# A change to a kernel

A Trainium2 kernel in Tile. Each change is traced through the code before it is run; then its result is given, and at the end why.

## The inputs

From the reference program:

~~~python
D_MODEL = 1024
BATCH = 1
SEQ = 1024
DEPTH = 1
DEC_BATCH = 8
DEC_SEQ = 8
PAST_LEN = 2048
PAGE_SIZE = 128
N_HEADS = 8
Q_LORA = 384
KV_LORA = 256
NOPE_DIM = 128
ROPE_DIM = 64
V_DIM = D_MODEL // N_HEADS
D_CONV = D_MODEL
CONV_W = 3
D_FF = 4 * D_MODEL
Q_BLOCK = 128
ROPE_THETA = 10000.0
EPS = 1e-6
ATTN_SCALE = (NOPE_DIM + ROPE_DIM) ** -0.5
IN_SPLITS = (Q_LORA, Q_LORA + KV_LORA, Q_LORA + KV_LORA + ROPE_DIM,
             Q_LORA + KV_LORA + ROPE_DIM + D_CONV,
             Q_LORA + KV_LORA + ROPE_DIM + 2 * D_CONV,
             Q_LORA + KV_LORA + ROPE_DIM + 3 * D_CONV)
D_IN = Q_LORA + KV_LORA + ROPE_DIM + 3 * D_CONV + 2 * D_MODEL
kernel_name = "hybrid_mla_shortconv_adaln_decoder_step"
_drawn_inputs = setup_inputs
def setup_inputs(seed: int = 0) -> dict:
    key = jax.random.key(seed)
    ks = jax.random.split(key, 24)
    n_pages = PAST_LEN // PAGE_SIZE
    n_used = DEC_BATCH * n_pages
    n_pool = (n_used * 5) // 4
    f32 = jnp.float32
    nrm = lambda k, s, sc: jax.random.normal(k, s, f32) * sc
    page_table = jax.random.permutation(ks[0], n_pool)[:n_used].reshape(DEC_BATCH, n_pages).astype(jnp.int32)
    return {
        "x_prompt": nrm(ks[1], (BATCH, SEQ, D_MODEL), 1.0),
        "x_sample": nrm(ks[2], (DEC_BATCH, DEC_SEQ, D_MODEL), 1.0),
        "cache_ckv": nrm(ks[3], (DEPTH, n_pool, PAGE_SIZE, KV_LORA), 1.0),
        "cache_krope": nrm(ks[4], (DEPTH, n_pool, PAGE_SIZE, ROPE_DIM), 1.0),
        "state_conv": nrm(ks[5], (DEPTH, DEC_BATCH, CONV_W - 1, D_CONV), 0.5),
        "page_table": page_table,
        "c_prompt": nrm(ks[6], (BATCH, D_MODEL), 1.0),
        "c_sample": nrm(ks[7], (DEC_BATCH, D_MODEL), 1.0),
        "w_ada": nrm(ks[8], (DEPTH, D_MODEL, 6 * D_MODEL), 0.5 * D_MODEL ** -0.5),
        "b_ada": nrm(ks[9], (DEPTH, 6 * D_MODEL), 0.02),
        "g_attn": 1.0 + nrm(ks[10], (DEPTH, D_MODEL), 0.02),
        "w_in": nrm(ks[11], (DEPTH, D_MODEL, D_IN), D_MODEL ** -0.5),
        "g_q": 1.0 + nrm(ks[12], (DEPTH, Q_LORA), 0.02),
        "w_q_b": nrm(ks[13], (DEPTH, Q_LORA, N_HEADS * (NOPE_DIM + ROPE_DIM)), Q_LORA ** -0.5),
        "g_kv": 1.0 + nrm(ks[14], (DEPTH, KV_LORA), 0.02),
        "w_kv_b": nrm(ks[15], (DEPTH, KV_LORA, N_HEADS * (NOPE_DIM + V_DIM)), KV_LORA ** -0.5),
        "conv_w": nrm(ks[16], (DEPTH, CONV_W, D_CONV), CONV_W ** -0.5),
        "w_o": nrm(ks[17], (DEPTH, D_MODEL, D_MODEL), D_MODEL ** -0.5),
        "g_mlp": 1.0 + nrm(ks[18], (DEPTH, D_MODEL), 0.02),
        "w_1": nrm(ks[19], (DEPTH, D_MODEL, D_FF), D_MODEL ** -0.5),
        "w_2": nrm(ks[20], (DEPTH, D_FF, D_MODEL), D_FF ** -0.5),
        "g_final": 1.0 + nrm(ks[21], (D_MODEL,), 0.02),
    }
def setup_inputs(seed=0):
    import zlib
    import numpy as np
    out = dict(_drawn_inputs(seed))
    spreads = {}
    factors = {'cache_ckv': 8.0,
     'cache_krope': 8.0,
     'g_q': 8.0,
     'w_q_b': 3.474,
     'g_kv': 2.911,
     'g_mlp': 6.673,
     'g_final': 7.713,
     'state_conv': 2.679}
    for name, (base, spread) in spreads.items():
        noise = np.random.default_rng([zlib.crc32(name.encode()), seed]).standard_normal(out[name].shape)
        drawn = base * np.exp(spread * noise) if base else spread * noise
        out[name] = __import__('jax').numpy.asarray(drawn.astype(out[name].dtype))
    for name, factor in factors.items():
        out[name] = (out[name] * factor).astype(out[name].dtype)
    return out
~~~

## The kernel

This version passes the check below. Parts that the changes do not touch are left out, as marked.

~~~python
from contextlib import ExitStack
import concourse.bass as bass
import concourse.tile as tile
from concourse import mybir
from concourse._compat import with_exitstack
from concourse.masks import make_identity
F32 = mybir.dt.float32
F32R = mybir.dt.float32r
I32 = mybir.dt.int32
AF = mybir.ActivationFunctionType
ALU = mybir.AluOpType
AX = mybir.AxisListType
PSUM = bass.MemoryType.PSUM
DRAM = bass.MemoryType.DRAM
P = 128
D = 1024
KT = D // P
TP = 1024
NSEQ = 8
NTOK = 8
# ... lines 21 to 29 stand in the diff
FF = 4096
NPG = 16
PAST = 2048
NEWK = PAST + NS
EPS = 1e-6
SCALE = (128 + 64) ** -0.5
PG = 2
BK, BV = 3, 3
NB = 13
RQ, RD = 2.5, 3.8
C_GA, C_GM, C_GF, C_GQ, C_GKV, C_CW, C_BADA = 0, 8, 16, 24, 27, 29, 53
NCV = 101
@with_exitstack
def hybrid_step(ctx, tc, xT, cT, wada, cvec, win, wqbs, wqn, wqr, wuk, wuv, wukT, wo, w1, w2,
# ... lines 44 to 46 left out
    def pool(**k):
        if k.get("space") != DRAM:
            k["reuse_waits"] = "tile"
        return tc.tile_pool(**k)
    def scope():
        return ctx.enter_context(ExitStack())
    const = ctx.enter_context(pool(name="const", bufs=1))
    dram = ctx.enter_context(pool(name="dram", bufs=1, space=DRAM))
    def bc(ap, n):
        return ap.unsqueeze(len(ap.shape)).broadcast_to(list(ap.shape) + [n])
    def f(ap):
        return ap.bitcast(F32)
    def split(h, l, src, eng=None):
        nc.scalar.copy(h, src)
        (eng or nc.vector).tensor_tensor(l, src, f(h), ALU.subtract)
    def seqs(ap):
        return ap.rearrange("p (b t) -> p b t", t=NTOK)
    cv = const.tile([P, NCV], F32, name="cv")
    pcc = scope()
# ... lines 66 to 72 left out
    nc.vector.memset(f(ones), 1.0)
    epsq = const.tile([P, 1], F32, name="epsq")
    nc.vector.memset(epsq, EPS)
    mod = const.tile([P, 24, 2, 10], F32, name="mod")
    cl = cc.tile([P, KT, 64], F32R, name="cl")
    A1 = cc.tile([P, KT, 10], F32, name="A1")
    A2 = const.tile([P, KT, 10], F32, name="A2")
    ga_d = dram.tile([NH, P, T], F32, name="ga_d")
    gbc_d = dram.tile([NH, P, T], F32, name="gbc_d")
    qa_d = dram.tile([P, 3, TP], F32, name="qa_d")
# ... lines 83 to 89 stand in the diff
        h = wp.tile([P, 1024], F32R, name="wh", tag="wh")
        l = wp.tile([P, 1024], F32R, name="wl", tag="wl")
        split(h[:, :n], l[:, :n], raw[:, :n], eng)
        return h, l
    def ones_sum(ps, ssum, wk, n):
        sh = wk.tile([P, 364], F32R, name="ssh", tag="ssh")
        sl = wk.tile([P, 364], F32R, name="ssl", tag="ssl")
        split(sh[:, :n], sl[:, :n], ssum)
        nc.tensor.matmul(ps[:, :n], ones, sh[:, :n], start=True, stop=False)
        nc.tensor.matmul(ps[:, :n], ones, sl[:, :n], start=False, stop=True)
    def rsqrt(r, ps, wk, n, C):
        y = wk.tile([P, 364], F32, name="rsy", tag="rsy")
        t = wk.tile([P, 364], F32, name="rst", tag="rst")
        nc.scalar.activation(y[:, :n], ps[:, :n], AF.Ln, bias=epsq, scale=1.0 / C)
        nc.scalar.activation(y[:, :n], y[:, :n], AF.Exp, scale=-0.5)
        nc.scalar.activation(t[:, :n], y[:, :n], AF.Square)
        nc.vector.scalar_tensor_tensor(t[:, :n], ps[:, :n], C * EPS, t[:, :n], ALU.add, ALU.mult)
        nc.vector.tensor_scalar(t[:, :n], t[:, :n], -0.5 / C, 1.5, ALU.mult, ALU.add)
        nc.vector.tensor_tensor(r, y[:, :n], t[:, :n], ALU.mult)
    def ada_load(wp, blk, eng=None):
        hs = []
        for q in range(2):
            h, l = load_w(wp, wada[blk, :, q * 1024:(q + 1) * 1024], 1024, eng if q else None)
            hs.append((h.rearrange("p (k n) -> p k n", k=4), l.rearrange("p (k n) -> p k n", k=4)))
        return hs
    def ada_mm(wk, mm, hs):
        ps = mm()
# ... lines 117 to 123 left out
        lo = wk.tile([10, 256], F32, name="adl", tag="adl", bufs=1)
        md = wk.tile([10, 256], F32, name="adm", tag="adm", bufs=1)
        nc.scalar.copy(lo, ps[32:42, :256])
        nc.vector.tensor_tensor(md, ps[0:10, :256], lo, ALU.add)
        return md
    def ada_fin(mm, blk, md):
# ... lines 130 to 132 left out
        b = cv[:, C_BADA + 2 * blk:C_BADA + 2 * blk + 2]
        nc.vector.tensor_tensor(mod[:, blk], pt[:, :20].rearrange("p (s c) -> p s c", s=2), bc(b, 10), ALU.add)
    def mod_split(uh, ul, x, r, A, B, c0, n, t, wk, pl=False):
        e = min(c0 + n, TP) - c0
        w = t[:, :e]
        nc.vector.scalar_tensor_tensor(w, x[:, :e], A[:, 0:1], r[:, :e], ALU.mult, ALU.mult)
        if pl:
            nc.scalar.activation(w, w, AF.Identity, bias=B[:, 0:1])
            split(uh[:, :e], ul[:, :e], w, nc.gpsimd)
        else:
            nc.scalar.activation(uh[:, :e], w, AF.Identity, bias=B[:, 0:1])
            nc.vector.scalar_tensor_tensor(ul[:, :e], w, B[:, 0:1], f(uh[:, :e]), ALU.add, ALU.subtract)
        if c0 + n > TP:
            s = wk.tile([P, NS], F32, name="mss", tag="mss")
            tt = nc.gpsimd.tensor_tensor
            tt(s, x[:, e:n], r[:, e:n], ALU.mult)
            tt(seqs(s), seqs(s), bc(A[:, 1:9], NTOK), ALU.mult)
            tt(seqs(s), seqs(s), bc(B[:, 1:9], NTOK), ALU.add)
            nc.scalar.copy(uh[:, e:n], s)
            tt(ul[:, e:n], s, f(uh[:, e:n]), ALU.subtract)
    uh, ul = [], []
    def ch_of(t, c0, n):
        return t[c0] if isinstance(t, dict) else t[:, c0:c0 + n]
    def mmk(ps, n, w, c0, k):
        a, b = w[0][:, k * P:(k + 1) * P], w[1][:, k * P:(k + 1) * P]
        h, l = ch_of(uh[k], c0, n), ch_of(ul[k], c0, n)
# ... lines 159 to 161 left out
    def mm24(ps, n, w, c0):
        for k in range(KT):
            mmk(ps, n, w, c0, k)
    pb = scope()
    upool = pb.enter_context(pool(name="upool", bufs=1))
    for k in range(KT):
        uh.append(upool.tile([P, T], F32R, name=f"uh{k}"))
        ul.append(upool.tile([P, T], F32R, name=f"ul{k}"))
    psm = pb.enter_context(pool(name="psm", bufs=4, space=PSUM))
    psx = pb.enter_context(pool(name="psx", bufs=1, space=PSUM, side="right"))
    wp = pb.enter_context(pool(name="wp", bufs=3))
    wk = pb.enter_context(pool(name="wk", bufs=2))
    gw = pb.enter_context(pool(name="gw", bufs=1))
    pdc = scope()
    dc = pdc.enter_context(pool(name="dc", bufs=1, side="right"))
# ... lines 177 to 184 left out
    convs = wk.tile([P, NH, 9, 2], F32, name="convs", bufs=1)
# ... lines 186 to 196 left out
    ssum = gw.tile([P, T], F32, name="ssum", tag="bz")
# ... lines 198 to 208 left out
    def half(i):
        if i < 14:
            hl = hls[i % 3]
        else:
            hl = hls[0] if i == 14 else [gw.tile([P, 1024], F32R, name="w15", tag=t) for t in ("vb", "bz")]
# ... lines 214 to 217 left out
    def rms_cols(dst, pt, wk, parts, n, C):
        st = list(range(0, n - P, P)) + [n - P]
# ... lines 220 to 226 left out
        nc.scalar.activation(r, r, AF.Exp, scale=-0.5)
# ... lines 228 to 237 left out
    nc.scalar.activation(sg, cin, AF.Exp, scale=-1.0)
# ... lines 239 to 246 left out
    sq = gw.tile([P, T], F32, name="sq", tag="vb")
# ... lines 248 to 262 left out
        ps = aux(("S", "tp")[k % 2])
# ... lines 264 to 274 left out
        for w, acc in zip(wq, accs):
# ... lines 276 to 286 left out
        for c0, n in CH:
# ... lines 288 to 294 left out
    def low_tile(kind, j, w, acc=None):
# ... lines 296 to 299 left out
        for ci, (c0, n) in enumerate(CH):
# ... lines 301 to 306 left out
            else:
                sq = wka.tile([P, 364], F32, name="lsq", tag="lsq")
# ... lines 309 to 324 left out
    for c0, n in CH:
        ps = mm()
# ... lines 327 to 354 left out
    st = wk.tile([P, NH, NSEQ, 2], F32, name="st", bufs=1)
# ... lines 356 to 369 left out
    def queries():
# ... lines 371 to 385 left out
        cs = rs[:, 0].unsqueeze(1).broadcast_to([64, NH, 32])
# ... lines 387 to 389 left out
        tt = nc.gpsimd.tensor_tensor
# ... lines 391 to 399 left out
        def put(dst, ps):
            src = ps.rearrange("p (h j s t) -> p s j h t", h=NH, s=2, t=NTOK)
# ... lines 402 to 414 left out
        pl = [aux("o"), aux("o2")]
# ... lines 416 to 440 left out
    def load_k(j, s, g):
        raw = ds.tile([P, PG, 384], F32, name="kraw", tag="kraw", bufs=BK)
# ... lines 443 to 450 left out
    def load_v(j, s, g):
        raw = ds.tile([P, PG, CL], F32, name="nraw", tag="nraw", bufs=BV)
# ... lines 453 to 470 left out
    def decode():
# ... lines 472 to 480 left out
        def p_t(Pp, g):
# ... lines 482 to 485 left out
            PT = ds.tile([P, PG, 4, 64], F32R, name="PT", tag="PT", bufs=2)
            src = pt[:, :PG * P].rearrange("p (g s n) -> p g s n", g=PG, s=2)
# ... lines 488 to 492 left out
        for j in range(4):
# ... lines 494 to 520 left out
            src = pt[:64, :P].rearrange("p (s n) -> p s n", s=2)
# ... lines 522 to 529 left out
            for g in range(NG_):
                PT = PTn
# ... lines 532 to 551 left out
            for c in range(2):
                src = pt[:, c * P:(c + 1) * P].rearrange("p (s h t) -> p h s t", s=2, h=NH)
# ... lines 554 to 573 left out
    NV = TP + 2 + NSEQ * (NTOK + 2)
    NZ = NV - 2
    def tail(c0, n):
        return min(c0 + n, TP) - c0
    def gate_tile(hd, i, w, sh):
        if i == 0:
            sh["vb"] = gw.tile([P, NV], F32, name="vb", tag="vb")
            sh["z"] = gw.tile([P, NV], F32, name="z", tag="z")
            sh["cg"] = gw.tile([P, T], F32, name="cg", tag="cg")
# ... lines 583 to 587 left out
        if i == 2:
            sh["bz"] = gw.tile([P, T], F32, name="bz", tag="bz")
        bz = sh.get("bz")
        for c0, n in CH:
# ... lines 592 to 617 left out
    def dense(first):
# ... lines 619 to 624 left out
        nxt, pend, sh = first, None, {}
        for p, (hd, i) in enumerate(items):
# ... lines 627 to 633 left out
            else:
                if i == 0:
                    sh = {}
# ... lines 637 to 644 left out
        for _ in side:
# ... lines 646 to 661 left out
    def load_s(src, n, tag, bufs):
        raw = wpc.tile([P, 512], F32, name="raw", tag="raw", bufs=2)[:, :n]
# ... lines 664 to 673 left out
    def load_t(pl, src, j):
        h = pl.tile([P, TP], F32R, name=f"lh{j}")
        l = pl.tile([P, TP], F32R, name=f"ll{j}")
        for a in (slice(0, 512), slice(512, 1024)):
            raw = wpc.tile([P, 512], F32, name="raw", tag="raw", bufs=2)
# ... lines 679 to 696 left out
    for _ in dn:
# ... lines 698 to 721 left out
    HB = 512
# ... lines 723 to 730 left out
    def u_rope(hp, c0):
# ... lines 732 to 734 left out
        ps = mmc() if hp else psS.tile([P, 2, 512], F32, name="S", tag="S")[:, 0]
# ... lines 736 to 738 left out
        cs = slice(c0, c0 + HB)
        nc.scalar.copy(stk[0][:64, cs], q[:64])
        nc.vector.tensor_tensor(stk[0][64:, cs], q[:64], f(stk[0][:64, cs]), ALU.subtract)
        nc.scalar.copy(stk[1][64:, cs], q[64:])
        nc.vector.tensor_tensor(stk[1][:64, cs], q[64:], f(stk[1][64:, cs]), ALU.subtract)
    def u_v(hp, kb2):
        vh, vl = vs[hp, kb2] = [wc.tile([P, 2, 256], F32R, name=x_, tag=x_, bufs=6) for x_ in ("vh", "vl")]
        wvh, wvl = w_p[hp][1]
        ps = mmc()
        for u in range(2):
            ks = slice((2 * kb2 + u) * P, (2 * kb2 + u + 1) * P)
            i = 0
            for c in range(2):
                w = slice(c * 256, c * 256 + 256)
# ... lines 753 to 756 left out
        split(vh.rearrange("p a n -> p (a n)"), vl.rearrange("p a n -> p (a n)"), ps)
    def tpc():
        return psm2.tile([P, 4, P], F32, name="tp", tag="tp")
    def u_qk(hd, which, c0):
        if (which, c0) == (0, 0):
            qk[hd] = [wc.tile([P, TP], F32R, name=x_, tag=x_) for x_ in ("qh", "ql", "kh", "kl")]
        h, l = qk[hd][2 * which:2 * which + 2]
        ps = mmc() if hd or which == 0 else tpc().rearrange("p a n -> p (a n)")
        if which == 0:
# ... lines 766 to 768 left out
        cs = slice(c0, c0 + HB)
        split(h[:, cs], l[:, cs], ps)
# ... lines 771 to 774 left out
    def s_tile(hd, i):
# ... lines 776 to 780 left out
        q_ = slice(i * P, (i + 1) * P)
        S = psS.tile([P, 2, 512], F32, name="S", tag="S")
        for e in reversed(range(ne)):
            cs = slice(e * w, (e + 1) * w)
            o = S[:, e, :w]
            nc.tensor.matmul(o, qh[:, q_], kh[:, cs], start=True, stop=False)
            nc.tensor.matmul(o, qh[:, q_], kl[:, cs], start=False, stop=False)
            nc.tensor.matmul(o, ql[:, q_], kh[:, cs], start=False, stop=False)
            nc.tensor.matmul(o, stk[:, q_], khh[:, cs], start=False, stop=False)
            nc.tensor.matmul(o, stk[:, q_], kll[:, cs], start=False, stop=True)
        dg = S[:, ne - 1, w - P:w]
        nc.vector.tensor_tensor(dg, dg, tri, ALU.add)
# ... lines 793 to 796 left out
        Pt = wc.tile([P, TP], F32, name="Pt", tag="Pt", bufs=3)
        sm = wc.tile([P, 1], F32, name="sm", tag="sm", bufs=3)
        nc.scalar.activation(Pt[:, :n].rearrange("p (e w) -> p e w", e=ne), sv, AF.Exp,
                             bias=mx, scale=SCALE, accum_out=sm)
        rc = wc.tile([P, 1], F32, name="rc", tag="rc", bufs=3)
        nc.vector.reciprocal(rc, sm)
        nc.scalar.mul(Pt[:, :n], Pt[:, :n], rc)
        return Pt
    def t_tile(i, Pt, PT):
        u = i % 2
        for b0 in range(0, i + 1, 4):
            nb = min(4, i + 1 - b0)
            if b0 // 4 >= len(PT):
                PT.append([wc.tile([P, 4, 256], F32R, name=x_, tag=x_, bufs=3) for x_ in ("PTh", "PTl")])
# ... lines 811 to 814 left out
            dst = slice(u * P, (u + 1) * P)
            split(h[:, :nb, dst], l[:, :nb, dst], tp[:, :nb])
    def av(hd, m, PT):
        cs = slice(m * 256, (m + 1) * 256)
        ga = wc.tile([P, 256], F32, name="ga", tag="ga")
        gb = wc.tile([P, 256], F32, name="gb", tag="gb", bufs=1)
        nc.sync.dma_start(ga, ga_d[hd, :, cs])
        nc.sync.dma_start(gb, gbc_d[hd, :, cs])
        v_ = slice((hd % 2) * P, (hd % 2) * P + P)
        o = mmc()
        nk = 2 * m + 2
        for b in range(nk):
            c0 = 0 if b < nk - 1 else P
            h, l = (t[:, b % 4, c0:] for t in PT[b // 4])
            vh, vl = (t[:, b % 2, v_] for t in vs[hd // 2, b // 2])
            nc.tensor.matmul(o[:, c0:256], vh, h, start=(b == 0), stop=False)
            nc.tensor.matmul(o[:, c0:256], vl, h, start=False, stop=False)
            nc.tensor.matmul(o[:, c0:256], vh, l, start=False, stop=(b == nk - 1))
# ... lines 833 to 840 stand in the diff
    first = units_pair(0)
# ... lines 842 to 860 stand in the diff
        w_p[hp] = w_pair(hp)
    fill = []
    Ps = {t: s_tile(0, t) for t in range(2)}
    PT, pend = [], None
    NT_ = NH * 8
    for t in range(NT_):
        hd, i = divmod(t, 8)
        if i == 0:
            if hd + 1 < NH:
                if hd:
# ... lines 871 to 874 left out
                if hd % 2 == 0 and hd + 2 < NH:
                    up_ = units_pair(hd // 2 + 1)
                    fill += up_[:2]
                    fill[1] = lambda u=fill[1], p=hd // 2 + 1: w_next(p, u)
                elif hd % 2 == 1:
                    fill += up_[2:4]
            else:
                papc.close()
                pwr.close()
                xlp = ctx.enter_context(pool(name="xlp", bufs=1, side="right"))
                pw = scope()
# ... lines 886 to 896 stand in the diff
                        if k < KT - 1:
# ... lines 898 to 904 stand in the diff
                        mds.append(ada_load(wpd, b + 1))
                    else:
                        wos.extend(load_w(wpd, wo[o]) for o in range(2))
                    md = ada_mm(wkd, mmc, cur)
                    fins.append(lambda: ada_fin(mmc, b, md))
                    if len(fins) > 1:
                        fins.pop(0)()
                def f_wo(o):
                    if fins:
                        fins.pop(0)()
                    wos.append(load_w(wpd, wo[(o + 2) % KT]))
                    ps = mmc()
                    mm24(ps, n0, wos[o], 0)
                    residual(o, ps, 0, 0, n0)
# ... lines 919 to 930 left out
        if i % 2 == 1:
            pend = (hd, i // 2, PT)
            PT = []
    av(*pend)
    for un in fill:
        un()
    pc.close()
    pcc.close()
    psm = ctx.enter_context(pool(name="psm3", bufs=8, space=PSUM))
    pup = scope()
    bfp = pup.enter_context(pool(name="bfp", bufs=1))
    xrp = pup.enter_context(pool(name="xrp", bufs=1))
# ... lines 943 to 982 stand in the diff
        nc.vector.scalar_tensor_tensor(t, ps[:, :n], D * EPS, t, ALU.add, ALU.mult)
        nc.vector.tensor_scalar(t, t, -0.5 / D, 1.5, ALU.mult, ALU.add)
# ... lines 985 to 1034 stand in the diff
        return raw
    def w_form(src):
# ... lines 1037 to 1123 stand in the diff
            tt_v(cols(H12, c), ga[c][:, :NC], cols(U2, c), ALU.add)
            act(H12, c)
        w = w_form(a22)
        for c in C2:
# ... lines 1128 to 1145 stand in the diff
    for p in range(NP_):
# ... lines 1147 to 1165 stand in the diff
        ch = chain[kk]
        if which == "a11":
            return w2_half(kk, 0, 0)
        if which == "a12":
            return w2_half(kk, 1, 0)
# ... lines 1171 to 1195 stand in the diff
            for kk in range(g, g + 4):
                pl = wfp if kk % 8 < 3 else wf2
                h, l = (pl.tile([P, 512], F32R, name=x_, tag=x_) for x_ in ("fh", "fl"))
                split(h, l, src_w(which, kk))
                ws.append((h, l))
                hs.append(h_form(name, kk))
            for (m, c), o in ps.items():
                for j in range(4):
                    a, a2 = (t[:, m * P:(m + 1) * P] for t in ws[j])
                    h, l = (cols(t, c) for t in hs[j])
# ... lines 1206 to 1256 stand in the diff
    for m in range(4):
        x_load(m, 1)
        for c in C2:
            residual(m, cols(V[m], c), 1, HT + c * NC, NC)
    down("s4", "b22", d3)
    pch.close()
# ... lines 1263 to 1279 stand in the diff
    nc.vector.tensor_tensor(dst, ps[:, :n], rt[:, 0], ALU.mult)
    for b in range(4):
        o = b ^ 1
        nc.vector.tensor_tensor(sw[o * 32:o * 32 + 32, :n], ps[b * 32:b * 32 + 32, :n],
                                rt[b * 32:b * 32 + 32, 1], ALU.mult)
    nc.gpsimd.tensor_tensor(dst, dst, sw[:, :n], ALU.add)
def _layout(i):
    import numpy as np
    def tiles(w, n):
        K, N = w.shape
        return w.reshape(K // P, P, N // n, n).transpose(2, 1, 0, 3).reshape(N // n, P, -1)
    def vec(v):
        return v.reshape(-1, P).T
    g = {k: np.asarray(v) for k, v in i.items()}
    a = {}
    x = np.concatenate([g["x_prompt"][0], g["x_sample"].reshape(NS, D)], 0)
    a["xT"] = x.T.reshape(KT, P, T).transpose(1, 0, 2)
    c = np.concatenate([g["c_prompt"], g["c_sample"], np.zeros((1, D), np.float32)], 0)
    a["cT"] = c.T.reshape(KT, P, 10).transpose(1, 0, 2)
# ... lines 1299 to 1309 left out
    qa, ckv, kr, bg, cg, xin, gA, gB = np.split(w, s[:-1], 1)
    per = [t[:, h * P:(h + 1) * P] for h in range(KT) for t in (cg, xin, bg, gB, gA)]
    a["win"] = tiles(np.concatenate([qa, ckv, kr, kr] + per, 1), P)
    qb = g["w_q_b"][0].reshape(QL, NH, 192)
# ... lines 1314 to 1317 left out
    kvb = g["w_kv_b"][0].reshape(CL, NH, 256)
# ... lines 1319 to 1321 left out
    a["wukT"] = uk.transpose(2, 1, 0).reshape(P, NH * CL)
    a["wo"] = tiles(g["w_o"][0], P)
    a["w1"] = tiles(g["w_1"][0], P)
# ... lines 1325 to 1334 left out
    pos = np.concatenate([np.arange(TP), np.tile(PAST + np.arange(NTOK), NSEQ)]).astype(f32)
    ang = (inv[:, None] * pos[None]).astype(np.float64)
    cs, sn = np.cos(ang).astype(f32), np.sin(ang).astype(f32)
    a["ropeT"] = np.stack([np.tile(cs, (4, 1)), np.concatenate([sn, -sn, sn, -sn], 0)], 1)
    a["ropeS"] = np.stack([cs[:, TP:].T, sn[:, TP:].T], 1)
# ... lines 1340 to 1342 left out
    k = np.arange(NS)
    dm = np.full((P, 4, NS), neg, f32)
# ... lines 1345 to 1354 left out
_ORDER = ["xT", "cT", "wada", "cvec", "win", "wqbs", "wqn", "wqr", "wuk", "wuv", "wukT", "wo", "w1", "w2",
          "ktab", "ntab", "state", "ptab", "ropeT", "ropeS", "triM", "decM"]
_OUTS = [("yT", (P, KT, T)), ("ckvT", (P, 2, T)), ("krT", (64, T)), ("convT", (P, NH, 9, 2))]
def kernel(**inputs):
# ... lines 1359 to 1364 left out
    for name in _ORDER:
        arr = lay[name]
        arrays[f"in_{name}"] = arr
        args.append(nc.dram_tensor(f"in_{name}", arr.shape, mybir.dt.from_np(arr.dtype), kind="ExternalInput").ap())
    for name, shape in _OUTS:
        args.append(nc.dram_tensor(f"out_{name}", shape, F32, kind="ExternalOutput").ap())
# ... lines 1371 to 1373 left out
    y = np.asarray(r["out_yT"]).transpose(2, 1, 0).reshape(T, D)
    ck = np.asarray(r["out_ckvT"]).transpose(2, 1, 0).reshape(T, CL)
# ... lines 1376 to 1382 left out
~~~

## The check

Each version is built for the chip and then run in the instruction-level simulator with its race detector on. The run must end, and the outputs must be finite and agree with the reference within bounds. A version can fail by a data race, a semaphore race, a deadlock, NaN or inf, wrong values, a read of memory that it has not written, or a refusal by the build. The simulator fills memory that was never written with NaN and refuses most reads of bytes that still belong to an earlier tile. Tile gives a tile its slot at its first write; tiles of one tag take their slots in the order in which the code first writes them, while other ready work may be reordered; a deadlock over slots is found when the kernel is built. The race detector takes semaphore waits and drains, with what follows from them, as order. Queue order serves between TensorE's matmuls and transposes, except in the row-tile case below; on another engine it does not order a compute instruction's write after an earlier compute instruction's read, whatever the distance. It also counts as data races, when nothing orders them, two engines on one PSUM bank and 32-partition quadrant, reads included; two matmuls from different row tiles of one tiling mode into one bank and quadrant; and two Pool instructions in which different Q7 cores both read or both write the same 16 partitions, the cores being counted from each operand's start partition. A wait on an engine's compute instruction covers its earlier compute instructions. Most reads of SBUF or PSUM bytes last written under another tensor's name are refused, padding included.

## Change 1, to the kernel above

~~~diff
--- before.py
+++ after.py
@@ -21,9 +21,9 @@
 NS = NSEQ * NTOK
 T = TP + NS
 CH = [(0, 364), (364, 362), (726, 362)]
+CW = [(0, 304), (304, 392), (696, 392)]
 HT = T // 2
 NC = HT // 2
-CD = [(0, NC), (NC, NC), (HT, NC), (HT + NC, NC)]
 NH = 8
 QL = 384
 CL = 256
@@ -83,7 +83,7 @@
     ckv_d = dram.tile([P, 2, TP], F32, name="ckv_d")
     kr_d = dram.tile([P, TP], F32, name="kr_d")
     mg_d = dram.tile([NH, P, T], F32, name="mg_d")
-    x1_d = dram.tile([KT, P, T], F32, name="x1_d")
+    x1_d = [[dram.tile([P, HT], F32, name=f"x1_d{k}_{s}") for s in range(2)] for k in range(KT)]
     def load_w(wp, src, n=1024, eng=None):
         raw = wp.tile([P, 1024], F32, name="raw", tag="raw", bufs=2)
         nc.sync.dma_start(raw[:, :n], src)
@@ -833,8 +833,8 @@
         mg = wc.tile([P, 256], F32, name="mg", tag="mg", bufs=1)
         nc.vector.tensor_tensor(mg, o[:, :256], ga, ALU.mult)
         nc.gpsimd.tensor_tensor(mg, mg, gb, ALU.add)
-        if hd == NH - 1 and m * 256 < NC:
-            e = min(256, NC - m * 256)
+        if hd == NH - 1 and m * 256 < CW[1][0]:
+            e = min(256, CW[1][0] - m * 256)
             a = slice(m * 256, m * 256 + e)
             split(uh[hd][0][:, a], ul[hd][0][:, a], mg[:, :e])
         nc.sync.dma_start(mg_d[hd, :, cs], mg)
@@ -842,19 +842,23 @@
     for un in first[:2] + units_head(0) + first[2:]:
         un()
     fins, wos, xh = [], [], []
-    def x_of(k, c0, n):
-        return xh[k][c0 // HT][:, c0 % HT:c0 % HT + n]
+    def pieces(c0, n):
+        for s in range(2):
+            a, b = max(c0, s * HT), min(c0 + n, (s + 1) * HT)
+            if a < b:
+                yield s, a - s * HT, a - c0, b - a
     def u_tiles(k, pl, c0, n):
         return [pl.tile([P, n], F32R, name=f"u{x_}{k}_{c0}", tag=f"u{x_}{k}_{c0}", bufs=1) for x_ in "hl"]
     def residual(k, ps, gsel, c0, n):
         g = mod[:, 16 + k, gsel]
-        e = tail(c0, n)
-        x = x_of(k, c0, n)
-        nc.vector.scalar_tensor_tensor(x[:, :e], ps[:, :e], g[:, 0:1], x[:, :e], ALU.mult, ALU.add)
-        if e < n:
-            t = wk.tile([P, NS], F32, name="rs_", tag="rs_", bufs=2)
-            nc.vector.tensor_tensor(seqs(t), seqs(ps[:, e:n]), bc(g[:, 1:9], NTOK), ALU.mult)
-            nc.gpsimd.tensor_tensor(x[:, e:], x[:, e:], t, ALU.add)
+        for s, a, o, m in pieces(c0, n):
+            x, p_ = xh[s][:, k, a:a + m], ps[:, o:o + m]
+            e = min(s * HT + a + m, TP) - s * HT - a
+            nc.vector.scalar_tensor_tensor(x[:, :e], p_[:, :e], g[:, 0:1], x[:, :e], ALU.mult, ALU.add)
+            if e < m:
+                t = wk.tile([P, NS], F32, name="rs_", tag="rs_", bufs=2)
+                nc.vector.tensor_tensor(seqs(t), seqs(p_[:, e:m]), bc(g[:, 1:9], NTOK), ALU.mult)
+                nc.vector.tensor_tensor(x[:, e:], x[:, e:], t, ALU.add)
     def w_next(hp, un=None):
         if un:
             un()
@@ -886,11 +890,11 @@
                 wpd = pw.enter_context(pool(name="wpd", bufs=4, side="right"))
                 pdd = scope()
                 w0 = pdd.enter_context(pool(name="w0", bufs=1, side="right"))
+                xh.append(xlp.tile([P, KT, HT], F32, name="xl"))
                 wkd = pdd.enter_context(pool(name="wkd", bufs=1, side="right"))
                 mds = [ada_load(wpd, 8 + NB)]
-                n0 = NC
+                n0 = CW[0][1]
                 for k in range(KT):
-                    xh.append([xlp.tile([P, HT], F32, name=f"xl{k}", tag=f"xl{k}")])
                     uh[k], ul[k] = [{0: t} for t in u_tiles(k, w0, 0, n0)]
                 def f_u(q):
                     for k in range(q, KT, 4):
@@ -898,7 +902,7 @@
                             raw = wkd.tile([P, n0], F32, name="mraw", tag="mraw", bufs=2)
                             nc.sync.dma_start(raw, mg_d[k, :, :n0])
                             split(uh[k][0], ul[k][0], raw)
-                        nc.sync.dma_start(xh[k][0], xT[:, k, :HT])
+                        nc.sync.dma_start(xh[0][:, k, :n0], xT[:, k, :n0])
                 def f_ada(b):
                     cur = mds.pop()
                     if b < 23:
@@ -943,40 +947,47 @@
     wk = pup.enter_context(pool(name="wk3", bufs=1))
     pmr = scope()
     upool = pmr.enter_context(pool(name="upool2", bufs=1))
+    wpe = pmr.enter_context(pool(name="wpe", bufs=2))
     mr = pmr.enter_context(pool(name="mr", bufs=2))
     tt_v, tt_g = nc.vector.tensor_tensor, nc.gpsimd.tensor_tensor
+    cr = CW[1][0]
+    C2 = range(2)
     def mm():
         return psm.tile([P, 512], F32, name="mm", tag="mm")
+    def behind(ins):
+        return tc.issue_after(ins.ins if hasattr(ins, "ins") else ins)
     for k in range(KT):
-        raw = mr.tile([P, T - NC], F32, name="mrest", tag="mrest")
-        nc.sync.dma_start(raw, mg_d[k, :, NC:])
-        for c0, n in CD[1:]:
+        raw = mr.tile([P, T - cr], F32, name="mrest", tag="mrest")
+        nc.sync.dma_start(raw, mg_d[k, :, cr:])
+        for c0, n in CW[1:]:
             uh[k][c0], ul[k][c0] = u_tiles(k, upool, c0, n)
-            split(uh[k][c0], ul[k][c0], raw[:, c0 - NC:c0 - NC + n])
+            split(uh[k][c0], ul[k][c0], raw[:, c0 - cr:c0 - cr + n])
+    xh.append(xrp.tile([P, KT, HT], F32, name="xr"))
     for k in range(KT):
-        xh[k].append(xrp.tile([P, HT], F32, name=f"xr{k}", tag=f"xr{k}"))
-        nc.sync.dma_start(xh[k][1], xT[:, k, HT:])
-    ssum = [wk.tile([P, HT], F32, name=f"ssum{i}") for i in range(2)]
+        nc.sync.dma_start(xh[0][:, k, cr:], xT[:, k, cr:HT])
+        nc.sync.dma_start(xh[1][:, k], xT[:, k, HT:])
+    ssum = [wk.tile([P, HT], F32, name=f"ssum{i}") for i in C2]
     def sq_acc(k, c0, n, eng, first):
-        a = ssum[c0 // HT][:, c0 % HT:c0 % HT + n]
-        if first:
-            nc.scalar.activation(a, x_of(k, c0, n), AF.Square)
-        else:
-            sq = wk.tile([P, NC], F32, name="sq2", tag="sq2", bufs=2)
-            nc.scalar.activation(sq, x_of(k, c0, n), AF.Square)
-            eng.tensor_tensor(a, a, sq, ALU.add)
+        for s, a, o, m in pieces(c0, n):
+            x, acc = xh[s][:, k, a:a + m], ssum[s][:, a:a + m]
+            if first:
+                nc.scalar.activation(acc, x, AF.Square)
+            else:
+                sq = wk.tile([P, 392], F32, name="sq2", tag="sq2", bufs=2)
+                nc.scalar.activation(sq[:, :m], x, AF.Square)
+                eng.tensor_tensor(acc, acc, sq[:, :m], ALU.add)
     def rs_of(last, c0, n):
         ps = mm()
         a = ssum[c0 // HT][:, c0 % HT:c0 % HT + n]
-        sh = wk.tile([P, NC], F32R, name="ssh", tag="ssh")
-        sl = wk.tile([P, NC], F32R, name="ssl", tag="ssl")
+        sh = wk.tile([P, NC], F32R, name="ssh", tag="ssh", bufs=2)
+        sl = wk.tile([P, NC], F32R, name="ssl", tag="ssl", bufs=2)
         split(sh, sl, a)
         nc.tensor.matmul(ps[:, :n], ones, sh, start=True, stop=False)
         nc.tensor.matmul(ps[:, :n], ones, sl, start=False, stop=not last)
         for i, s in enumerate(last):
             nc.tensor.matmul(ps[:, :n], f(ones), s, start=False, stop=(i == len(last) - 1))
-        y = wk.tile([P, NC], F32, name="rsy", tag="ssh")
-        t = wk.tile([P, NC], F32, name="rst", tag="ssl")
+        y = wk.tile([P, NC], F32, name="rsy", tag="ssh", bufs=2)
+        t = wk.tile([P, NC], F32, name="rst", tag="ssl", bufs=2)
         nc.scalar.activation(y, ps[:, :n], AF.Ln, bias=epsq, scale=1.0 / D)
         nc.scalar.activation(y, y, AF.Exp, scale=-0.5)
         nc.scalar.activation(t, y, AF.Square)
@@ -985,50 +996,87 @@
         nc.vector.tensor_tensor(a, y, t, ALU.mult)
     tc.keep_in_program_order(nc.scalar.preload_act_table_set("natural_log_exp_and_others"))
     for k in range(KT):
-        sq_acc(k, *CD[0], nc.gpsimd, k == 0)
+        sq_acc(k, *CW[0], nc.gpsimd, k == 0)
+    def wo_load(o, pl=None):
+        if pl is None:
+            return load_w(wpd, wo[o])
+        raw = wpd.tile([P, 1024], F32, name="raw", tag="raw", bufs=2)
+        nc.sync.dma_start(raw, wo[o])
+        h = pl.tile([P, 1024], F32R, name="wh", tag="wh")
+        l = pl.tile([P, 1024], F32R, name="wl", tag="wl")
+        split(h, l, raw)
+        return h, l
+    def mm24_last(ps, n, w, c0):
+        for k in range(KT):
+            a, b = w[0][:, k * P:(k + 1) * P], w[1][:, k * P:(k + 1) * P]
+            h, l = uh[k][c0], ul[k][c0]
+            nc.tensor.matmul(ps[:, :n], a, h, start=(k == 0), stop=False)
+            nc.tensor.matmul(ps[:, :n], a, l, start=False, stop=False)
+            ins = nc.tensor.matmul(ps[:, :n], b, h, start=False, stop=(k == KT - 1))
+        return ins
     def wo_tile(o, w, c0, n):
         ps = mm()
-        mm24(ps, n, w, c0)
+        ins = mm24_last(ps, n, w, c0)
         residual(o, ps, 0, c0, n)
-        sq_acc(o, c0, n, nc.gpsimd if o < KT - 1 else nc.vector, o == 0)
-    def wo_pass(q, chunks):
-        for o in range(KT):
-            if q * KT + o + 2 < 3 * KT:
-                wos.append(load_w(wpd, wo[(o + 2) % KT]))
-            for c0, n in chunks:
-                wo_tile(o, wos[q * KT + o], c0, n)
-    def u_norm(k, half):
-        x, r = xh[k][half], ssum[half]
-        nc.sync.dma_start(x1_d[k, :, half * HT:(half + 1) * HT], x)
-        A, B = A2[:, k], mod[:, 8 + k, 1]
+        sq_acc(o, c0, n, nc.vector, o == 0)
+        for s in C2:
+            if c0 < (s + 1) * HT <= c0 + n:
+                nc.sync.dma_start(x1_d[o][s], xh[s][:, o])
+        return ins
+    forms = {}
+    def form_of(pl, name):
+        forms[name] = [pl.tile([P, 4, HT], F32R, name=name + x_, tag=name + x_) for x_ in "hl"]
+    def form(name, src, q):
+        h, l = (t[:, q:q + 2] for t in forms[name])
+        split(h, l, src[:, q:q + 2])
+    def u_norm(half, q):
+        x, r = xh[half], ssum[half]
+        y = x[:, q:q + 4]
+        tt_v(y, y, r.unsqueeze(1).broadcast_to([P, 4, HT]), ALU.mult)
         e = HT if half == 0 else TP - HT
+        for k in range(q, q + 4):
+            nc.scalar.activation(x[:, k, :e], x[:, k, :e], AF.Identity,
+                                 scale=A2[:, k, 0:1], bias=mod[:, 8 + k, 1, 0:1])
         if e < HT:
-            s, tt = x[:, e:], tt_g
-            tt(s, s, r[:, e:], ALU.mult)
-            tt(seqs(s), seqs(s), bc(A[:, 1:9], NTOK), ALU.mult)
-            tt(seqs(s), seqs(s), bc(B[:, 1:9], NTOK), ALU.add)
-        w = x[:, :e]
-        nc.vector.scalar_tensor_tensor(w, w, A[:, 0:1], r[:, :e], ALU.mult, ALU.mult)
-        nc.scalar.activation(w, w, AF.Identity, bias=B[:, 0:1])
-    forms = {}
-    def form(pl, name, kk, src, eng=None):
-        hl = [pl.tile([P, HT], F32R, name=f"{name}{x_}{kk}", tag=f"{name}{x_}{kk}") for x_ in "hl"]
-        split(*hl, src, eng)
-        forms[name, kk] = hl
-    wo_pass(1, CD[1:2])
-    for c0, n in CD[:2]:
-        rs_of((), c0, n)
-    for k in range(KT):
-        u_norm(k, 0)
-        form(bfp, "b11" if k < 4 else "b21", k % 4, xh[k][0])
-    wo_pass(2, CD[2:])
+            s = y[:, :, e:].rearrange("p k (b t) -> p k b t", t=NTOK)
+            tt_v(s, s, bc(A2[:, q:q + 4, 1:9], NTOK), ALU.mult)
+            tt_v(s, s, bc(mod[:, 8 + q:12 + q, 1, 1:9], NTOK), ALU.add)
+    form_of(bfp, "b11")
+    w8 = {0: wos[KT], 1: wos[KT + 1]}
+    for o in (2, 3):
+        w8[o] = wo_load(o)
+    for o in (4, 5):
+        w8[o] = wo_load(o, wpe)
+    for o in (0, 1):
+        for c0, n in CW[1:]:
+            wo_tile(o, w8[o], c0, n)
+    for o in (6, 7):
+        w8[o] = wo_load(o)
+    for o in range(2, KT):
+        wo_tile(o, w8[o], *CW[1])
+    for o in range(2, KT):
+        ins = wo_tile(o, w8[o], *CW[2])
+        if o == 2:
+            with behind(ins):
+                for c in C2:
+                    rs_of((), c * NC, NC)
+            u_norm(0, 0)
+            for j in (0, 2):
+                form("b11", xh[0][:, :4], j)
+            u_norm(0, 4)
     pdd.close()
     pmr.close()
     pw.close()
     tfp = pup.enter_context(pool(name="tfp", bufs=1))
+    form_of(tfp, "b21")
+    for j in (0, 2):
+        form("b21", xh[0][:, 4:], j)
     pw1 = ctx.enter_context(pool(name="w1p", bufs=6, side="right"))
     wfp = ctx.enter_context(pool(name="wfp", bufs=3, side="right"))
-    p1p = ctx.enter_context(pool(name="p1p", bufs=2, side="right"))
+    LEAD = 3
+    psu = scope()
+    p1p = psu.enter_context(pool(name="p1p", bufs=LEAD, side="right"))
+    sp = psu.enter_context(pool(name="sp", bufs=1, side="right"))
     def w_half(src):
         raw = pw1.tile([P, 512], F32, name="raw", tag="raw")
         nc.sync.dma_start(raw, src)
@@ -1037,87 +1085,96 @@
         h, l = (wfp.tile([P, 512], F32R, name=x_, tag=x_) for x_ in ("fh", "fl"))
         split(h, l, src)
         return h, l
+    def cols(t, c):
+        return t[:, c * NC:(c + 1) * NC]
     def product(ps, w, b, c, first, last):
         cs = slice(c * NC, (c + 1) * NC)
         for kk in range(4):
             a, a2 = (t[:, kk * P:(kk + 1) * P] for t in w)
-            h, l = (t[:, cs] for t in forms[b, kk])
+            h, l = (t[:, kk, cs] for t in forms[b])
             nc.tensor.matmul(ps[:, :NC], a, h, start=(first and kk == 0), stop=False, skip_group_check=True)
             nc.tensor.matmul(ps[:, :NC], a, l, start=False, stop=False, skip_group_check=True)
-            nc.tensor.matmul(ps[:, :NC], a2, h, start=False, stop=(last and kk == 3), skip_group_check=True)
+            ins = nc.tensor.matmul(ps[:, :NC], a2, h, start=False, stop=(last and kk == 3), skip_group_check=True)
+        return ins
     def t_forms():
-        b11, b21 = [x[0] for x in xh[:4]], [x[0] for x in xh[4:]]
-        b12, b22 = [x[1] for x in xh[:4]], [x[1] for x in xh[4:]]
-        for c0, n in CD[2:]:
-            rs_of((), c0, n)
-        for kk in range(4):
-            u_norm(kk, 1)
-            u_norm(kk + 4, 1)
-            form(tfp, "b22", kk, b22[kk])
-            tt_v(b11[kk], b12[kk], b11[kk], ALU.subtract)
-            tt_g(b12[kk], b22[kk], b12[kk], ALU.subtract)
-            tt_v(b22[kk], b22[kk], b11[kk], ALU.subtract)
-            form(tfp, "t2", kk, b22[kk])
-        for kk in range(4):
-            form(tfp, "t1", kk, b11[kk])
-        for kk in range(4):
-            form(tfp, "t3", kk, b12[kk])
-        for kk in range(4):
-            tt_g(b21[kk], b21[kk], b22[kk], ALU.subtract)
-            form(tfp, "t4", kk, b21[kk])
+        b11, b21, b12, b22 = xh[0][:, :4], xh[0][:, 4:], xh[1][:, :4], xh[1][:, 4:]
+        for name in ("t2", "t1", "t3", "b22"):
+            form_of(tfp, name)
+        T2 = tfp.tile([P, 4, HT], F32, name="t2f", tag="t4h")
+        u_norm(1, 0)
+        u_norm(1, 4)
+        h_ = [slice(q, q + 2) for q in (0, 2)]
+        for s in h_:
+            tt_v(b12[:, s], b12[:, s], b11[:, s], ALU.subtract)
+            tt_v(T2[:, s], b22[:, s], b12[:, s], ALU.subtract)
+            form("t2", T2, s.start)
+        for s in h_:
+            form("t1", b12, s.start)
+        for s in h_:
+            tt_v(b11[:, s], T2[:, s], b11[:, s], ALU.subtract)
+            form("t3", b11, s.start)
+        for s in h_:
+            form("b22", b22, s.start)
+        for s in h_:
+            tt_v(b21[:, s], b21[:, s], T2[:, s], ALU.subtract)
+        form_of(tfp, "t4")
+        for s in h_:
+            form("t4", b21, s.start)
     NP_ = FF // P // 2
     h_d = {}
     def slot(q):
-        return (xlp if q < 8 else xrp).tile([P, HT], F32, name="slot", tag=f"xl{q}" if q < 8 else f"xr{q - 8}")
-    C2 = range(2)
-    def cols(t, c):
-        return t[:, c * NC:(c + 1) * NC]
+        return xh_up[q // 8][:, q % 8]
+    xh_up = list(xh)
     def up_left(p, st):
-        a11, a12 = st["u"] = [w_half(w1[2 * p, :, q * 512:q * 512 + 512]) for q in range(2)]
+        st["u"] = [w_half(w1[2 * p, :, q * 512:q * 512 + 512]) for q in range(2)]
         st["al"] = [mm() for _ in C2]
         st["p1"] = p1p.tile([P, HT], F32, name="p1", tag="p1")
-        w = w_form(a11)
+        w = w_form(st["u"][0])
         for c in C2:
-            product(st["al"][c], w, "b11", c, True, False)
+            ins = product(st["al"][c], w, "b11", c, True, False)
             nc.scalar.copy(cols(st["p1"], c), st["al"][c][:, :NC])
+        return ins
     def up_left2(p, st):
         w = w_form(st["u"][1])
         for c in C2:
             product(st["al"][c], w, "b21", c, False, True)
+    def act(H, c, src=None):
+        h = cols(H, c)
+        nc.scalar.activation(h, h if src is None else src, AF.Relu)
+        nc.scalar.activation(h, h, AF.Square)
     def up_rest(p, st, whole):
         a11, a12 = st["u"]
         a21, a22 = [w_half(w1[2 * p + 1, :, q * 512:q * 512 + 512]) for q in range(2)]
-        s1, s2, s3 = (slot(q + 8 * (p % 2))[:, :512] for q in range(3))
-        tt_g(s1, a21, a22, ALU.add)
-        tt_g(s2, s1, a11, ALU.subtract)
+        tt_s = tt_g if whole else tt_v
+        s1, s2, s3 = (sp.tile([P, 512], F32, name=x_, tag=x_) for x_ in ("s1", "s2", "s3"))
+        U2, U3, H11 = (slot(q) for q in ((8, 9, 10), (2, 3, 4))[p % 2])
+        H22, H12, H21, T1, T2, T3, T4 = (slot(q) for q in (11, 12, 13, 14, 15, 0, 1))
+        p1 = st["p1"]
+        tt_s(s1, a21, a22, ALU.add)
+        tt_s(s2, s1, a11, ALU.subtract)
+        if not whole:
+            for c in C2:
+                act(H11, c, st["al"][c][:, :NC])
         be, ga = [mm() for _ in C2], [mm() for _ in C2]
-        U2, U3 = slot(5), slot(6)
-        p1 = st["p1"]
-        H11, H21, H22, T1, T2, T3, T4, H12 = (slot(q) for q in (12, 13, 14, 3, 11, 15, 4, 7))
         w = w_form(s2)
         for c in C2:
             product(be[c], w, "t2", c, True, False)
             tt_v(cols(U2, c), be[c][:, :NC], cols(p1, c), ALU.add)
-        tt_g(s2, a12, s2, ALU.subtract)
+        tt_s(s2, a12, s2, ALU.subtract)
         w = w_form(s1)
         for c in C2:
             product(ga[c], w, "t1", c, True, False)
-        tt_g(s3, a11, a21, ALU.subtract)
+        tt_s(s3, a11, a21, ALU.subtract)
         w = w_form(s3)
         for c in C2:
             product(be[c], w, "t3", c, False, False)
             tt_v(cols(U3, c), be[c][:, :NC], cols(p1, c), ALU.add)
             tt_v(cols(H22, c), ga[c][:, :NC], cols(U3, c), ALU.add)
+            act(H22, c)
         if whole:
             up_left2(p, st)
-        def act(H, c, src=None):
-            h = cols(H, c)
-            nc.scalar.activation(h, h if src is None else src, AF.Relu)
-            tt_g(h, h, h, ALU.mult)
-        for c in C2:
-            act(H22, c)
-        for c in C2:
-            act(H11, c, st["al"][c][:, :NC])
+            for c in C2:
+                act(H11, c, st["al"][c][:, :NC])
         w = w_form(s2)
         for c in C2:
             product(ga[c], w, "b22", c, False, True)
@@ -1128,18 +1185,18 @@
             product(be[c], w, "t4", c, False, True)
             tt_v(cols(H21, c), be[c][:, :NC], cols(p1, c), ALU.add)
             act(H21, c)
-        for c in C2:
-            tt_v(cols(T1, c), cols(H12, c), cols(H11, c), ALU.subtract)
-            tt_g(cols(T3, c), cols(H22, c), cols(H12, c), ALU.subtract)
-            tt_v(cols(T2, c), cols(H22, c), cols(T1, c), ALU.subtract)
-            tt_v(cols(T4, c), cols(H21, c), cols(T2, c), ALU.subtract)
+        tt_v(T1, H12, H11, ALU.subtract)
+        tt_v(T3, H22, H12, ALU.subtract)
+        tt_v(T2, H22, T1, ALU.subtract)
+        tt_v(T4, H21, T2, ALU.subtract)
         for n_, t in (("b11", H11), ("b21", H21), ("b22", H22), ("t1", T1), ("t2", T2), ("t3", T3), ("t4", T4)):
             d = h_d[n_, p] = dram.tile([P, HT], F32, name=f"h_{n_}_{p}")
             nc.sync.dma_start(d, t)
-    LEAD = 2
     sts = [{} for _ in range(NP_)]
-    for p in range(LEAD):
-        up_left(p, sts[p])
+    ins = [up_left(p, sts[p]) for p in range(LEAD)][1]
+    with behind(ins):
+        for c in C2:
+            rs_of((), HT + c * NC, NC)
     for p in range(LEAD):
         up_left2(p, sts[p])
     t_forms()
@@ -1147,19 +1204,20 @@
         if p >= LEAD:
             up_left(p, sts[p])
         up_rest(p, sts[p], p >= LEAD)
+    psu.close()
     pup.close()
     pdn = scope()
     hfp = pdn.enter_context(pool(name="hfp", bufs=8))
     acp = pdn.enter_context(pool(name="acp", bufs=1))
     wk = pdn.enter_context(pool(name="wk4", bufs=1))
     wf2 = pdn.enter_context(pool(name="wf2", bufs=5))
-    xrp = pdn.enter_context(pool(name="xrq", bufs=1))
+    xop = pdn.enter_context(pool(name="xop", bufs=1))
     pch = scope()
     chp = pch.enter_context(pool(name="chp", bufs=1))
-    ssum = [wk.tile([P, HT], F32, name=f"ssum{i}") for i in C2]
+    ssum = [wk.tile([P, HT], F32, name=f"ssd{i}") for i in C2]
     p1, p5, U, V = ([acp.tile([P, HT], F32, name=f"{n_}_{m}") for m in range(4)] for n_ in ("p1", "p5", "uu", "vv"))
     chain = [chp.tile([P, 512], F32, name=f"ch{kk}") for kk in range(NP_)]
-    xh = [[None, None] for _ in range(KT)]
+    xh = [None, xop.tile([P, KT, HT], F32, name="xo")]
     def w2_half(kk, row, half):
         return w_half(w2[2 * kk + row, :, half * 512:half * 512 + 512])
     def src_w(which, kk):
@@ -1171,25 +1229,25 @@
         if which == "a22":
             return w2_half(kk, 1, 1)
         if which == "s1":
-            tt_g(ch, w2_half(kk, 0, 1), w2_half(kk, 1, 1), ALU.add)
+            tt_v(ch, w2_half(kk, 0, 1), w2_half(kk, 1, 1), ALU.add)
         elif which == "s2":
-            tt_g(ch, ch, w2_half(kk, 0, 0), ALU.subtract)
+            tt_v(ch, ch, w2_half(kk, 0, 0), ALU.subtract)
         elif which == "s4":
-            tt_g(ch, w2_half(kk, 1, 0), ch, ALU.subtract)
+            tt_v(ch, w2_half(kk, 1, 0), ch, ALU.subtract)
         else:
             t = w2_half(kk, 0, 0)
-            tt_g(t, t, w2_half(kk, 0, 1), ALU.subtract)
+            tt_v(t, t, w2_half(kk, 0, 1), ALU.subtract)
             return t
         return ch
     turn = [0]
     def h_form(name, kk):
         turn[0] += 1
-        raw = slot(turn[0] % 4)
+        raw = xh_up[0][:, turn[0] % 8]
         nc.sync.dma_start(raw, h_d[name, kk])
         hl = [hfp.tile([P, HT], F32R, name=f"g{x_}", tag=f"g{x_}") for x_ in "hl"]
         split(*hl, raw)
         return hl
-    def down(which, name, done):
+    def down(which, name, done, after=None):
         ps = {(m, c): mm() for c in C2 for m in range(4)}
         for g in range(0, NP_, 4):
             ws, hs = [], []
@@ -1206,51 +1264,53 @@
                     z, e = g == 0 and j == 0, g == NP_ - 4 and j == 3
                     nc.tensor.matmul(o[:, :NC], a, h, start=z, stop=False)
                     nc.tensor.matmul(o[:, :NC], a, l, start=False, stop=False)
-                    nc.tensor.matmul(o[:, :NC], a2, h, start=False, stop=e)
+                    ins = nc.tensor.matmul(o[:, :NC], a2, h, start=False, stop=e)
                 if g == NP_ - 4:
-                    done(m, c, o[:, :NC])
+                    done(m, c, o[:, :NC], ins)
+            if after and g == 0:
+                after(ins)
     def x_load(k, half):
-        t = xh[k][half] = xrp.tile([P, HT], F32, name=f"xo{k}", tag=f"xo{k}")
-        nc.sync.dma_start(t, x1_d[k, :, half * HT:(half + 1) * HT])
+        nc.sync.dma_start(xh[half][:, k], x1_d[k][half])
     def keep(ts):
-        return lambda m, c, ps: nc.scalar.copy(cols(ts[m], c), ps)
-    def d6(m, c, ps):
+        return lambda m, c, ps, ins: nc.scalar.copy(cols(ts[m], c), ps)
+    def d6(m, c, ps, ins):
         tt_v(cols(U[m], c), ps, cols(p1[m], c), ALU.add)
-        tt_g(cols(V[m], c), cols(U[m], c), cols(p5[m], c), ALU.add)
-    def late_sq(k, c0, first=False):
-        sq_acc(k, c0, NC, nc.gpsimd if k % 2 else nc.vector, first)
-        if k % 3 == 1:
-            x = x_of(k, c0, NC)
-            nc.scalar.mul(x, x, cv[:, C_GF + k:C_GF + k + 1])
+        tt_v(cols(V[m], c), cols(U[m], c), cols(p5[m], c), ALU.add)
     def f_out(c0, n):
-        r = ssum[c0 // HT][:, c0 % HT:c0 % HT + n]
+        s, a = c0 // HT, c0 % HT
         for k in range(KT):
-            o = x_of(k, c0, n)
-            if k % 3 == 1:
-                tt_g(o, o, r, ALU.mult)
-            else:
-                nc.vector.scalar_tensor_tensor(o, o, cv[:, C_GF + k:C_GF + k + 1], r, ALU.mult, ALU.mult)
+            o = xh[s][:, k, a:a + n]
+            nc.vector.scalar_tensor_tensor(o, o, cv[:, C_GF + k:C_GF + k + 1], ssum[s][:, a:a + n], ALU.mult, ALU.mult)
             nc.sync.dma_start(yT[:, k, c0:c0 + n], o)
-    def d3(m, c, ps):
+    def d3(m, c, ps, ins):
         c0 = HT + c * NC
         residual(m, ps, 1, c0, NC)
-        late_sq(m, c0, m == 0)
-    def d7(m, c, ps):
+        sq_acc(m, c0, NC, nc.vector, m == 0)
+    def d7(m, c, ps, ins):
         c0, u = HT + c * NC, cols(U[m], c)
         tt_v(u, ps, u, ALU.add)
         v = cols(p5[m], c)
-        tt_g(v, v, u, ALU.add)
+        tt_v(v, v, u, ALU.add)
         residual(4 + m, v, 1, c0, NC)
-        late_sq(4 + m, c0)
-    def d4(m, c, ps):
+        sq_acc(4 + m, c0, NC, nc.vector, False)
+    def d4(m, c, ps, ins):
         residual(4 + m, ps, 1, c * NC, NC)
-        late_sq(4 + m, c * NC, m == 0)
-    def d2(m, c, ps):
+        sq_acc(4 + m, c * NC, NC, nc.vector, m == 0)
+    sqs = {}
+    def d2(m, c, ps, ins):
         residual(m, ps, 1, c * NC, NC)
-        late_sq(m, c * NC)
-        if m == 3:
-            rs_of((), c * NC, NC)
-            f_out(c * NC, NC)
+        if m < 2:
+            sq_acc(m, c * NC, NC, nc.vector, False)
+        else:
+            sqs[m, c] = wk.tile([P, NC], F32, name="sql", tag="sql", bufs=4)
+            nc.scalar.activation(sqs[m, c], cols(xh[0][:, m], c), AF.Square)
+        if (m, c) == (2, 1):
+            with behind(ins):
+                rs_of((sqs[2, 0], sqs[3, 0]), 0, NC)
+            f_out(0, NC)
+        if (m, c) == (3, 1):
+            rs_of((sqs[2, 1], sqs[3, 1]), NC, NC)
+            f_out(NC, NC)
     down("a11", "b11", keep(p1))
     down("s1", "t1", keep(p5))
     down("s2", "t2", d6)
@@ -1263,17 +1323,20 @@
     for m in range(4):
         x_load(4 + m, 1)
     down("s3", "t3", d7)
-    xrp = pdn.enter_context(pool(name="xlq", bufs=1))
+    xlq = pdn.enter_context(pool(name="xlq", bufs=1))
+    xh[0] = xlq.tile([P, KT, HT], F32, name="xlo")
     for m in range(4):
         x_load(4 + m, 0)
         x_load(m, 0)
         for c in C2:
             residual(4 + m, cols(U[m], c), 1, c * NC, NC)
             residual(m, cols(p1[m], c), 1, c * NC, NC)
-    for c0, n in CD[2:]:
-        rs_of((), c0, n)
-        f_out(c0, n)
-    down("a22", "t4", d4)
+    def right_out(ins):
+        for c in C2:
+            with behind(ins):
+                rs_of((), HT + c * NC, NC)
+            f_out(HT + c * NC, NC)
+    down("a22", "t4", d4, right_out)
     down("a12", "b21", d2)
 def rope(nc, wk, dst, ps, rt, n):
     sw = wk.tile([P, 512], F32, name="rsw", tag="rsw", bufs=1)
~~~

### Trace

1. Hunks in order.
 - `CD` becomes `CW` = (0,304), (304,392), (696,392). HT = 544, NC = 272.
 - `x1_d` becomes 16 DRAM tiles.
 - `av` splits up to column 304.
 - `x_of` becomes `pieces`, and `residual` runs per half.
 - `xh` holds one [P, 8, 544] tile per half (`xlp`, `xrp`).
 - New pool `wpe`; `sq2` is 392 wide; `ssh`/`ssl` get two buffers.
 - The output projection is reordered with `w8` and `behind`.
 - `form_of` groups four blocks per tile; `b21` moves to `tfp`; `T2` shares tag `t4h`.
 - `LEAD` goes 2 to 3; `p1p` gets `bufs=LEAD`; pool `sp` is new; tag `raw` in `w1p` keeps six buffers.
 - Slots become slices of `xh_up`; `act` on H11 moves forward for the first p.
 - Down phase: `xop`, `xlq`, `right_out`, `sqs`, and `rs_of` with a non-empty `last`.

2. Column arithmetic. `pieces(304, 392)` gives (0, 304, 0, 240) and (1, 0, 240, 152); `pieces(696, 392)` gives (1, 152, 0, 392). In `residual` the last has e = min(1088, 1024) - 696 = 328, which leaves 64 sample columns, the width of `rs_`. For c0 = 816, m = 272: e = 208, again 64 left. In `av`, m = 0 splits 256 columns and m = 1 splits 48, ending at 304 = `n0`. All columns of `x` are covered once.

3. Is `x1_d` stored before its columns are final? The test `c0 < (s + 1) * HT <= c0 + n` is true for s = 0 at c0 = 304 and for s = 1 at c0 = 696. Columns 0 to 303 got their residual in `f_wo`, and half 1's first 152 columns came with the (304, 392) chunk. The stores follow the last residual in code order and precede `u_norm`'s overwrite, so tracked dependencies order both.

4. Projection weights, tags `wh`/`wl` in `wpd`, four slots: wos[8], wos[9], w8[2], w8[3] are live, and w8[4], w8[5] sit in `wpe` with two. w8[6] and w8[7] are loaded after tiles 0 and 1 have run both remaining chunks, and take their slots. This ring has enough room.

5. `rs_of` after `wo_tile(2, ..., *CW[2])`: all o have finished columns up to 695 by then, so `ssum[0]` is complete. The `behind` edge points to an earlier matmul, which needs nothing from these sums.

6. `t_forms` algebra. `b12` becomes b12 - b11 = t1; `T2` = b22 - t1; `b11` becomes T2 - b11 = b22 - b12 = t3; `b21` becomes b21 - T2 = t4. These match the old values. `T2` is last read by the second `b21` subtraction, ahead of the first write of `t4h`, so the shared slot closes.

7. Space in the up phase, in bytes. Left: `bfp` 17408, `xrp` 17408, `wk3` 4352 + 3136 + 4352 + 512 = 12352, `tfp` six forms 104448; sum 151616. Right: `xlp` 17408, `w1p` 12288, `wfp` 12288, `p1p` 6528, `sp` 6144; sum 54656. Together 206272, and the printed constants add about 3200: 209472 against about 212,800. The remaining constants are in lines left out, so this stays a small margin, not a fault.

8. PSUM slots with `LEAD = 3`: the three `al` pairs take six of eight `mm` slots, and the two right-half `rs_of` tiles take the other two and release them. `up_rest(0)` needs four for `be` and `ga`. The moved `act(H11, c, st["al"][c][:, :NC])` frees pair 0, giving four. PSUM was rebalanced for the larger lead.

9. Was the SBUF weight ring rebalanced too? `pw1 = ... pool(name="w1p", bufs=6, ...)`, and every `w_half` does `raw = pw1.tile([P, 512], F32, name="raw", tag="raw")` with no override. Each `up_left(p)` calls `w_half` twice and stores both in `st["u"]`.
 - p = 0: a11, a12 take slots 0, 1.
 - p = 1: slots 2, 3.
 - p = 2: slots 4, 5. The ring is full.

10. Can any of these slots be released before `up_rest(0)` loads more? `up_left` reads a11 through `w_form(st["u"][0])`, and `up_left2` reads a12. But `up_rest` reads the same raw tiles: `tt_s(s2, s1, a11, ALU.subtract)`, `tt_s(s2, a12, s2, ALU.subtract)`, `tt_s(s3, a11, a21, ALU.subtract)`. So all six still have a reader to come; for p = 1 and 2 it lies in a later `up_rest`.

11. `up_rest(0)` starts with `a21, a22 = [w_half(...) for q in range(2)]`. The first write of a21 is its load, the seventh tile of the tag, and it needs a free slot. The earliest possible release is a11 or a12 of p = 0.
 - a11's last read is in `s3`, which needs a21; its read in `s2` needs `s1` = a21 + a22.
 - a12's read in `s2` needs the earlier `s2`, hence `s1`, hence a21.
 - p = 1's pair waits for its own a21 and a22, which come later in the same tag.
 - p = 2's pair likewise.
 Every release depends on the load that waits for a release. Reordering other work cannot help, because tiles of the tag are first written in code order.

12. Count against the old code: with `LEAD = 2`, four raws are held and a21, a22 fill slots 5 and 6 exactly. `LEAD = 3` needs eight. Does `t_forms` in between free any? It touches none of these raws.

13. Down phase, briefly. `right_out` runs after g == 0, while eight accumulators hold all eight `mm` slots. Its tile waits until `d4` frees one in the last group; the later accumulating matmuls do not need it, so no cycle appears. In `d2`, `sqs[2, 0]` and `sqs[3, 0]` are written before (2, 1), and blocks 4 to 7, 0 and 1 are in `ssum[0]`, so the sum is complete.

14. Weighing: the arithmetic, storage order and PSUM count hold. The `w1p` ring is short by two slots with a dependency cycle through a21, on every schedule. Tile should find the slot deadlock while building, before any data is computed. The thin SBUF margin ranks far behind. The forecast is a deadlock.

Verdict before the run: it deadlocks (chance of passing: 3 in 100).

### Result

The version deadlocked.

~~~text
DeadlockException: Deadlock detected!
Tile raw_13624 (needed by I-13625, InstDMACopy from kernel.py::1082) is waiting for a slot of tag 'raw' (without tag= or offset=, a tile's tag is its name) of pool 'w1p' (bufs=6); all of that tag's slots are held by raw_13346, raw_13348, raw_13383, raw_13385, raw_13420, raw_13422.
If the tiles on a line above must be live at the same time, raise bufs= for their tag or give some of them another tag.
  line 1434, in kernel: with tile.TileContext(nc, schedule_with_timeline_sim=True) as tc:
~~~

## Trying a fix

Steps 9 to 12 found this fault: six raws of tag 'raw' in pool 'w1p' (bufs=6), raw_13346 to raw_13422, are the three held pairs, and raw_13624 is the seventh. A repair needs eight slots. By step 7 two more, 4096 bytes, overrun its margin of about 3,300, so `s3` moves to the unused slot 5.

~~~diff
--- before.py
+++ after.py
@@ -1072,5 +1072,5 @@
     for j in (0, 2):
         form("b21", xh[0][:, 4:], j)
-    pw1 = ctx.enter_context(pool(name="w1p", bufs=6, side="right"))
+    pw1 = ctx.enter_context(pool(name="w1p", bufs=8, side="right"))
     wfp = ctx.enter_context(pool(name="wfp", bufs=3, side="right"))
     LEAD = 3
@@ -1147,5 +1147,6 @@
         a21, a22 = [w_half(w1[2 * p + 1, :, q * 512:q * 512 + 512]) for q in range(2)]
         tt_s = tt_g if whole else tt_v
-        s1, s2, s3 = (sp.tile([P, 512], F32, name=x_, tag=x_) for x_ in ("s1", "s2", "s3"))
+        s1, s2 = (sp.tile([P, 512], F32, name=x_, tag=x_) for x_ in ("s1", "s2"))
+        s3 = slot(5)[:, :512]
         U2, U3, H11 = (slot(q) for q in ((8, 9, 10), (2, 3, 4))[p % 2])
         H22, H12, H21, T1, T2, T3, T4 = (slot(q) for q in (11, 12, 13, 14, 15, 0, 1))
~~~

Six held raws plus a21 and a22 make eight, and up_rest(0) then releases four, so the cycle is gone. The rings add 4096 bytes and s3 gives back 2048: 211520 against about 212,800 by step 7's count, leaving about 1,300 for constants that are not printed. Slot 5 has no other user in the up phase, and its earlier readers stand before s3 in code. The main risks are that thin margin and a later fault never reached; a pass is more likely than not. Chance of passing: 72 in 100.

The patched version passed the check.

The run confirms that the patch cures the deadlock and that the pools fit, though it was not run on a chip. It does not show that moving `s3` was needed, nor the margin of about 1,300 bytes. "A repair needs eight slots" holds only while all three lead pairs stay resident. Slot 5 does have other users: `u_norm`, `form("b21", ...)` and `t_forms` touch block 5. `s3` gives up its own `sp` buffer and must follow those accesses.

## Why change 1 failed

The deciding rule comes from the message: a tile waits while all slots of its tag are held, so where every release depends on the load that waits, a ring needs room for every tile with a reader still to come plus those loaded before the first release. In the kernel before the change `LEAD = 2` protected these lines: four held plus a21 and a22 make six.

On a chip. The build stops while the instructions are being ordered, so no program exists and nothing reaches a chip.

On a chip. The build stops while the instructions are being ordered, so no program exists and nothing reaches a chip.

The trace in hindsight. The forecast of a deadlock was right. Steps 9 to 11 decided it, and step 12's count of eight against six slots holds. Step 7 recounts to 206272 bytes plus about 3200, but rests partly on constants in lines left out; the patched version needs 2048 bytes more by that count and still fits. Step 1 is wrong in one detail: `if not whole` moves `act` on H11 forward for every p below `LEAD`, that is for 0, 1 and 2, not only for the first. The pass of the patched version also bears out steps 5, 8 and 13 as far as the check goes: the `behind` edges, the eight `mm` slots and `right_out` are the same there. No second fault showed.

To carry over. When a change raises how many iterations run ahead, count for every tag the tiles each one leaves with a reader still to come, add those that the first consumer loads before it can release any, and compare with `bufs`; rebalancing PSUM and `p1p` says nothing about the weight ring.
